# A change to a kernel

A Trainium2 kernel in Tile. Each change is traced through the code before it is run; then its result is given, and at the end why.

## The inputs

From the reference program:

~~~python
D_MODEL = 1024
BATCH = 1
SEQ = 256
DEPTH = 2
EPS = 1e-6
HEAD_DIM = 64
ATTN_PATTERNS = ((128, 1), (512, 4), (2048, 16))
N_ATTN_GROUPS = 3
HEADS_PER_GROUP = 8
N_ATTN_HEADS = N_ATTN_GROUPS * HEADS_PER_GROUP
ATTN_WIDTH = N_ATTN_HEADS * HEAD_DIM
ATTN_OUT_WIDTH = HEADS_PER_GROUP * HEAD_DIM
ROPE_THETA = 10000.0
SSD_WIDTH = 2 * D_MODEL
SSD_HEAD_DIM = 64
SSD_HEADS = SSD_WIDTH // SSD_HEAD_DIM
SSD_GROUPS = 8
SSD_HEADS_PER_GROUP = SSD_HEADS // SSD_GROUPS
SSD_STATE = 128
SSD_CHUNK = 128
SSD_CONV = 4
SSD_XBC_WIDTH = SSD_WIDTH + 2 * SSD_GROUPS * SSD_STATE
LRU_BLOCKS = 16
LRU_BLOCK_WIDTH = 80
LRU_WIDTH = LRU_BLOCKS * LRU_BLOCK_WIDTH
LRU_CONV = 4
LRU_C = 8.0
N_BRANCHES = 3
IN_SPLITS = (ATTN_WIDTH, ATTN_WIDTH, ATTN_WIDTH, SSD_WIDTH, SSD_XBC_WIDTH, SSD_HEADS,
             LRU_WIDTH, LRU_WIDTH, N_BRANCHES * D_MODEL)
IN_COLS = sum(IN_SPLITS)
MOE_GROUPS = 4
EXPERTS_PER_GROUP = 8
N_EXPERTS = MOE_GROUPS * EXPERTS_PER_GROUP
TOP_K = 2
~~~

The reference program's inputs, by name, type and shape:

~~~text
x: float32 [1, 256, 1024]
c: float32 [1, 1024]
positions: int32 [1, 256]
ada_w: float32 [2, 1024, 6144]
ada_b: float32 [2, 6144]
norm1_g: float32 [2, 1024]
norm2_g: float32 [2, 1024]
w_in: float32 [2, 1024, 16416]
ssd_conv_w: float32 [2, 4, 4096]
ssd_conv_b: float32 [2, 4096]
ssd_dt_bias: float32 [2, 32]
ssd_a_log: float32 [2, 32]
ssd_d: float32 [2, 32]
ssd_norm_g: float32 [2, 2048]
lru_conv_w: float32 [2, 4, 1280]
lru_conv_b: float32 [2, 1280]
lru_w_r: float32 [2, 16, 80, 80]
lru_b_r: float32 [2, 1280]
lru_w_i: float32 [2, 16, 80, 80]
lru_b_i: float32 [2, 1280]
lru_lambda: float32 [2, 1280]
w_br_attn: float32 [2, 512, 1024]
w_br_ssd: float32 [2, 2048, 1024]
w_br_lru: float32 [2, 1280, 1024]
w_out: float32 [2, 1024, 1024]
router_wg: float32 [2, 1024, 4]
router_bg: float32 [2, 4]
router_we: float32 [2, 1024, 4, 8]
router_be: float32 [2, 4, 8]
exp_w_gate: float32 [2, 32, 1024, 512]
exp_w_up: float32 [2, 32, 1024, 512]
exp_w_down: float32 [2, 32, 512, 1024]
final_g: float32 [1024]
~~~

## The kernel

This version passes the check below. Parts that the changes do not touch are left out, as marked.

~~~python
import math
from collections import deque
from contextlib import ExitStack, nullcontext
import numpy as np
import concourse.bass as bass
import concourse.tile as tile
from concourse import mybir
F32 = mybir.dt.float32
F32R = mybir.dt.float32r
I32 = mybir.dt.int32
AF = mybir.ActivationFunctionType
OP = mybir.AluOpType
AX = mybir.AxisListType
DEPTH = 2
EPS = 1e-6
NEG = -1e30
CAP = 64
SSD_EVERY = 4
N_PAGES, N_HALF = 41, 10
DENSE, BRANCH, OUT, MOE, MOE_END = (4, 8), (99, 9), (99, 3), (99, 4), (99, 18)
Q0, K0, V0, Z0, X0, DT0, LG0, LX0, MG0 = 0, 1536, 3072, 4608, 6656, 10752, 10784, 12064, 13344
def _chunks():
    ch = []
    def put(kind, i, c0, n=512):
        ch.append((kind, i, [(c0, c0 + n)]))
    b0, c0 = X0 + 2048, X0 + 3072
    for s in range(2):
        put("B", s, b0 + 512 * s)
        put("C", s, c0 + 512 * s)
        put("X", 2 * s, X0 + 1024 * s)
        put("X", 2 * s + 1, X0 + 1024 * s + 512)
    for g in range(3):
        put("v", g, V0 + 512 * g)
    for hp in range(4):
        for kind, base in (("q", Q0), ("k", K0)):
            ch.append((kind, hp, [(base + (8 * g + 2 * hp + j) * 64 + 32 * e, base + (8 * g + 2 * hp + j) * 64 + 32 * e + 32)
                                  for e in range(2) for g in range(3) for j in range(2)]))
    for i in range(4):
        put("z", i, Z0 + 512 * i)
    for n in range(2):
        put("m", (n, 1), MG0 + 1024 + 512 * n)
    put("lx", 0, LX0)
    put("lx", 1, LX0 + 512)
    ch.append(("lxg", 0, [(LX0 + 1024, LX0 + 1280), (LG0, LG0 + 256)]))
    put("lg", 0, LG0 + 256)
    put("lg", 1, LG0 + 768)
    for b in (0, 2):
        for n in range(2):
            put("m", (n, b), MG0 + 1024 * b + 512 * n)
    return ch
CHUNKS = _chunks()
CHUNK_W = [sum(hi - lo for lo, hi in pieces) for _, _, pieces in CHUNKS]
CHUNK_AT = [1024 * sum(CHUNK_W[:i]) for i in range(len(CHUNKS) + 1)]
def _straddles(i):
    return 0 < i < 10 and (128 * i) % 80 != 0
LRU_B = [0]
for _i in range(10):
    LRU_B.append(LRU_B[-1] + (4 if _straddles(_i) else 2))
_COLS = {}
_nc = 0
# ... lines 61 to 64 left out
NCOL = _nc
MODC = _COLS["cw"][0]
_CONST = {}
def _consts():
    i = np.arange(128)
    parts = []
    def put(name, a):
        off = sum(p.shape[1] for p in parts)
        _CONST[name] = (off, off + a.shape[1])
        parts.append(np.ascontiguousarray(a, dtype=np.float32))
    le = (i[:, None] <= i[None, :]).astype(np.float32)
    put("ident", np.eye(128))
    put("le", le)
    put("ones", np.ones((128, 1)))
    put("gt", 1.0 - le)
    put("sel", i[:, None] % 32 == 0)
    put("fold", i[:, None] % 32 == np.arange(32)[None, :])
    put("freq", np.broadcast_to((np.float32(10000.0) ** (-np.arange(32, dtype=np.float32) / np.float32(32)))[None],
# ... lines 83 to 92 left out
CONSTS = _consts()
EARLY = _CONST["mask"][0]
def bc(ap, shape):
    return ap.to_broadcast(shape)
class Pages:
    def __init__(self, pool, n):
        self.pool, self.n, self.live, self.on_free = pool, n, 0, None
        self.peak = 0
    def get(self, shape, dtype, name):
        assert self.live < self.n, name
        self.live += 1
        self.peak = max(self.peak, self.live)
        return self.pool.tile(shape, dtype, name=name, tag="page")
    def free(self, n=1):
        self.live -= n
        if self.on_free:
            self.on_free()
class Ring:
    def __init__(self, nc, pages, loads):
        self.nc, self.pages, self.loads = nc, pages, deque(loads)
        self.ready = deque()
        self.reserve = 0
        self.ahead = 8
        pages.on_free = self.pump
        self.on = False
    def start(self):
        self.on = True
        self.pump()
    def pump(self):
        while self.on and self.loads and len(self.ready) < self.ahead and self.pages.live < self.pages.n - self.reserve:
            self.issue()
    def issue(self):
        shape, src = self.loads.popleft()
        t = self.pages.get(shape, F32, "w")
        self.last = self.nc.sync.dma_start(t, src).ins
        self.ready.append(t)
    def take(self):
        if not self.ready:
            self.issue()
        t = self.ready.popleft()
        self.pump()
        return t
class Side:
    def __init__(self):
        self.clock, self.threads = 0, []
    def add(self, gen):
        self.threads.append([self.clock, gen])
    def tick(self, most=3):
        self.clock += 1
        n = 0
        for t in list(self.threads):
            if n >= most:
                break
            if t[0] <= self.clock:
                n += 1
                try:
                    t[0] = self.clock + next(t[1])
                except StopIteration:
                    self.threads.remove(t)
    def drain(self, keep=0):
        while len(self.threads) > keep:
            self.tick(99)
def trunk(tc, a, out, dbg=None):
    nc = tc.nc
    ctx = ExitStack()
    with ctx:
        cpool = ctx.enter_context(tc.tile_pool(name="const", bufs=1))
        small = ctx.enter_context(tc.tile_pool(name="small", bufs=1))
        ppool = ctx.enter_context(tc.tile_pool(name="pages", bufs=N_PAGES))
        psum = ctx.enter_context(tc.tile_pool(name="ps", bufs=1, space=bass.MemoryType.PSUM))
        Trunk(tc, nc, a, out, cpool, small, ppool, psum, dbg).run()
class Trunk:
    def __init__(self, tc, nc, a, out, cpool, small, ppool, psum, dbg):
        self.tc, self.nc, self.a, self.out = tc, nc, a, out
        self.cpool, self.small, self.psum = cpool, small, psum
        self.dbg = dbg
        self.pages = Pages(ppool, N_PAGES)
        self.side = Side()
        self.nmain = 0
        self.nsplit = 0
        self.on_pool = False
        self.table_op = None
    def dump(self, name, ap):
        if self.dbg and name in self.dbg:
            self.nc.gpsimd.dma_start(self.dbg[name], ap)
    def const(self, name):
        lo, hi = _CONST[name]
        return self.cn[:, lo:hi]
    def col(self, l, name):
        lo, hi = _COLS[name]
        if lo < MODC:
            return self.modc[:, l, lo:hi]
        assert l == self.cols_of
        return self.cols[:, lo - MODC:hi - MODC]
    def k(self, shape, name, bufs=2, dtype=F32):
        return self.small.tile(shape, dtype, name=name, tag=name, bufs=bufs)
    def half(self, shape, name, dtype=F32):
        return self.small.tile(shape, dtype, name=name, tag="half", bufs=N_HALF)
    def warm(self, f, after):
        t = self.k([128, 1], "warm", 1)
        self.act(t, after, f, scale=0.0)
    def pm(self):
        t = self.psum.tile([128, 512], F32, name="pm", tag="pm", bufs=4)
        return t
    def ps(self):
        t = self.psum.tile([128, 512], F32, name="pside", tag="pside", bufs=4)
        return t
    def after(self, ins):
        return self.tc.issue_after(ins) if ins else nullcontext()
    def mm(self, o, l, r, start=True, stop=True):
        return self.nc.tensor.matmul(o, l, r, start=start, stop=stop, skip_group_check=True)
    def mm3(self, o, lh, ll, rh, rl, start, stop):
        self.mm(o, lh, rh, start, False)
        self.mm(o, lh, rl, False, False)
        self.mm(o, ll, rh, False, stop)
    def tr(self, o, i):
        self.nc.tensor.transpose(o, i, self.ident)
    def act(self, o, i, f, chain=False, **kw):
        if not chain and f in (AF.Copy, AF.Identity, AF.Square):
            self.nc.scalar.activation(out=o, in_=i, func=f, **kw)
            return
        with self.after(self.table_op):
            self.table_op = self.nc.scalar.activation(out=o, in_=i, func=f, **kw).ins
    def copy(self, o, i):
        self.nc.scalar.activation(out=o, in_=i, func=AF.Copy)
    def tt(self, o, x, y, op):
        self.nc.vector.tensor_tensor(out=o, in0=x, in1=y, op=op)
    def ts(self, o, x, s1, op0, s2=None, op1=None):
        if op1 is None:
            self.nc.vector.tensor_scalar(o, x, s1, None, op0=op0)
        else:
            self.nc.vector.tensor_scalar(o, x, s1, s2, op0=op0, op1=op1)
    def stt(self, o, x, s, y, op0, op1):
        self.nc.vector.scalar_tensor_tensor(out=o, in0=x, scalar=s, in1=y, op0=op0, op1=op1)
    def rmax(self, o, x):
        self.nc.vector.tensor_reduce(out=o, in_=x, axis=AX.X, op=OP.max)
    def rsum(self, o, x):
        self.nc.vector.tensor_reduce(out=o, in_=x, axis=AX.X, op=OP.add)
    def split_act(self, hi, lo, src, n=None):
        self.copy(hi, src)
        self.tt(lo, src, hi.bitcast(F32), OP.subtract)
    def run(self):
        nc, a = self.nc, self.a
        self.cn = self.cpool.tile([128, CONSTS.shape[1]], F32, name="cn")
        self.modc = self.cpool.tile([128, DEPTH, MODC], F32, name="modc")
        self.x = [self.pages.get([128, 1024], F32, f"x{b}") for b in range(2)]
        cT = self.cpool.tile([128, 8], F32, name="cT")
        pos = self.cpool.tile([128, 2], I32, name="pos")
        nc.scalar.dma_start(cT, a["c"])
        for b in range(2):
            nc.scalar.dma_start(self.x[b], a["x"][b * 128:(b + 1) * 128])
        nc.scalar.dma_start(self.modc, a["modc"])
        nc.scalar.dma_start(self.cn[:, 0:EARLY], a["consts"][:, 0:EARLY])
        nc.gpsimd.dma_start(pos, a["positions"])
        self.load_cols(0)
        self.ident = self.const("ident")
        self.eps = self.cpool.tile([128, 1], F32, name="eps")
        nc.vector.memset(self.eps, EPS)
        self.ler = self.cpool.tile([128, 128], F32R, name="ler")
        self.oner = self.cpool.tile([128, 1], F32R, name="oner")
        self.gtr = self.cpool.tile([128, 128], F32R, name="gtr")
        self.acol = [self.cpool.tile([128, 32], F32, name=f"acol{l}") for l in range(DEPTH)]
        ca = self.k([128, 8], "ca", 1)
        self.act(ca, cT, AF.Silu)
        self.c32 = self.cpool.tile([128, 8, 32], F32, name="c32")
        nc.vector.tensor_copy(self.c32, bc(ca[:, :, None], [128, 8, 32]))
        self.filler = {}
        jobs = self.jobs = [self.layer_jobs(l) for l in range(DEPTH)]
        loads = []
        for l in range(DEPTH):
            for phase in jobs[l]:
                loads += [j.loads[q] for j, q in phase if q is not None]
            for j in self.filler[l]:
                loads += j.loads
            loads += self.expert_loads(l)
        self.ring = Ring(nc, self.pages, loads)
        self.dense_claim()
        self.ring.reserve, self.ring.ahead = 6, 99
        self.ring.start()
        with self.after(self.ring.last):
            nc.sync.dma_start(self.cn[:, EARLY:], a["consts"][:, EARLY:])
        self.pos_in = pos
        for l in range(DEPTH):
            self.layer(l, jobs[l])
        self.final()
    def load_cols(self, l):
        self.cols = self.k([128, NCOL - MODC], "cols", 1)
        self.rows = self.k([128, 100], "rows", 1)
        self.nc.gpsimd.dma_start(self.cols, self.a["cols"][l])
        self.nc.gpsimd.dma_start(self.rows, self.a["rows"][l])
        self.cols_of = l
    def rope_tables(self, pos):
        nc = self.nc
        pf = self.k([128, 2], "pf", 1)
        nc.vector.tensor_copy(pf, pos)
        self.cos = self.cpool.tile([128, 2, 32], F32, name="cos")
        self.sin = self.cpool.tile([128, 2, 32], F32, name="sin")
        self.nsin = self.cpool.tile([128, 2, 32], F32, name="nsin")
        ang = self.k([128, 2, 32], "ang", 1)
        kk = self.k([128, 2, 32], "angk", 1)
        for b in range(2):
            self.ts(ang[:, b], self.const("freq"), pf[:, b:b + 1], OP.mult)
        big = 12582912.0
        self.ts(kk, ang, 1.0 / (2 * math.pi), OP.mult, big, OP.add)
        self.ts(kk, kk, big, OP.subtract)
        c1 = 6.28125
        c2 = 0.0019350051879882812
        c3 = 2 * math.pi - c1 - c2
        for c in (c1, c2, c3):
            self.stt(ang, kk, -c, ang, OP.mult, OP.add)
        self.ts(ang, ang, math.pi - 1e-6, OP.min, -(math.pi - 1e-6), OP.max)
        self.act(self.sin, ang, AF.Sin)
        self.stt(kk, ang, -1.0, ang, OP.mult, OP.max)
        self.ts(kk, kk, -1.0, OP.mult, math.pi / 2, OP.add)
        self.act(self.cos, kk, AF.Sin)
        self.ts(self.nsin, self.sin, -1.0, OP.mult)
    def ada_job(self, l, n, kind, i):
        return Job(self, "ada", [([128, 2, 512], self.a["ada_w"][l, n, q]) for q in range(4)], (l, n, kind, i))
    def gate_page(self, l, i):
        g = self.gate[l, i] = self.pages.get([128, 1024], F32, "gate")
        src = self.a["ada_b"][l:l + 1, (2 + 3 * i) * 1024:(3 + 3 * i) * 1024]
        self.nc.gpsimd.dma_start(g, bass.AP(tensor=src.tensor, offset=src.offset, ap=[[0, 128], [1, 1024]]))
    def ada_finish(self, job):
        l, n, kind, i = job.arg
        co = self.half([128, 512], "cond")
        p = job.banks[0] if kind == "c" and l == self.l == 0 and i < 16 else self.ps()
        if kind == "g":
            self.copy(co, job.banks[0])
            if i == 0:
                self.gate_page(l, 0)
            g = self.gate[l, i // 2]
            self.mm(p, bc(self.const("sel"), [128, 128]), co)
            o = g[:, (i % 2) * 512:(i % 2) * 512 + 512]
            self.tt(o, p, o, OP.add)
            return
        self.nc.vector.transpose(out=co, in_=job.banks[0])
        for b in range(4):
            self.mm(p[32 * b:32 * b + 32, 0:4], self.const("fold"), co.rearrange("p (t b r) -> p b t r", t=4, b=4)[:, b, :, 0])
        o = self.acol[l][:, i:i + 4]
        bias = {0: "bsc1", 8: "bsh1", 16: "bsc2", 24: "bsh2"}[i - i % 8]
        b = self.col(l, bias)[:, i % 8:i % 8 + 4]
        self.tt(o, p[:, 0:4], b, OP.add)
        if i < 8 or 16 <= i < 24:
            g = self.col(l, "n1" if i < 8 else "n2")[:, i % 8:i % 8 + 4]
            self.stt(o, o, 1.0, g, OP.add, OP.mult)
    def rstd(self, o, ss, n):
        self.act(o, ss, AF.Sqrt, scale=1.0 / n, bias=self.eps)
        self.nc.vector.reciprocal(o, o)
    def square(self, b, n, ss, junk):
        self.act(junk, self.x[b][:, 512 * n:512 * n + 512], AF.Square, accum_out=ss[:, n:n + 1])
        if n == 0:
            self.ts(ss[:, 0:1], ss[:, 0:1], 1.0 / 1024, OP.mult, EPS, OP.add)
    def rms(self, ss):
        r = self.k([128, 1], "rs", 4)
        self.act(r, ss[:, 1:2], AF.Sqrt, scale=1.0 / 1024, bias=ss[:, 0:1])
        self.nc.vector.reciprocal(r, r)
        return r
    def norm(self, b, junk):
        ss = self.k([128, 2], "ss", 4)
        for n in range(2):
            self.square(b, n, ss, junk[:, 512 * n:512 * n + 512])
        return self.rms(ss)
    def dense_claim(self):
        self.hT, self.hh, self.hl = [[self.pages.get([128, 4, 256], d, n) for h in range(2)]
                                     for n, d in (("hT", F32), ("hh", F32R), ("hl", F32R))]
    def dense_norm(self, l):
        self.dg = []
        for b in range(2):
            d = self.half([128, 128], "dg")
            self.ts(d, self.ident, self.norm(b, self.hh[b].rearrange("p k t -> p (k t)")), OP.mult)
            self.dg.append(d)
    def dense_x(self, h):
        for kp in (2 * h, 2 * h + 1):
            p = self.ps().rearrange("p (k t) -> p k t", k=2)
            for k in range(2):
                kc = 2 * kp + k
                for b in range(2):
                    self.mm(p[:, k, b * 128:(b + 1) * 128], self.x[b][:, kc * 128:(kc + 1) * 128], self.dg[b])
            self.dense_xT[kp] = p
    def dense_T(self, l, h):
        for i in range(2):
            s = slice(2 * i, 2 * i + 2)
            self.modulate(l, 0, 2 * h + i, self.dense_xT[2 * h + i])
            self.split_act(self.hh[h][:, s], self.hl[h][:, s], self.hT[h][:, s])
            self.prepare_to(2 * h + i + 1 if l else i + 1)
        self.pages.free()
    def modulate(self, l, which, kp, p):
        gs = self.acol[l][:, 16 * which:16 * which + 8]
        sh = self.acol[l][:, 16 * which + 8:16 * which + 16]
        for k in range(2):
            kc = 2 * kp + k
            o = self.hT[kc // 4][:, kc % 4]
            if k:
                self.act(o, p[:, k], AF.Identity, scale=gs[:, kc:kc + 1], bias=sh[:, kc:kc + 1])
            else:
                self.ts(o, p[:, k], gs[:, kc:kc + 1], OP.mult, sh[:, kc:kc + 1], OP.add)
    def x_T(self, kp, xn):
        p = self.ps().rearrange("p (k t) -> p k t", k=2)
        for k in range(2):
            kc = 2 * kp + k
            for b in range(2):
                self.tr(p[:, k, b * 128:(b + 1) * 128], xn[b][:, kc * 128:(kc + 1) * 128])
        return p
    def router_start(self, l):
        gs, sh = self.acol[l][:, 16:24], self.acol[l][:, 24:32]
        wr = self.k([128, 8, 36], "wr", 1)
        self.nc.gpsimd.dma_start(wr, self.a["w_router"][l])
        yield 1
        p = self.ps()
        for kc in range(8):
            self.mm(p[:, 0:36], bc(sh[:, kc:kc + 1], [128, 128]), wr[:, kc], kc == 0, kc == 7)
        self.rbias = self.k([128, 36], "rbias", 1)
        self.tt(self.rbias, p[:, 0:36], self.rows[:, 64:100], OP.add)
        self.tt(wr, wr, bc(gs[:, :, None], [128, 8, 36]), OP.mult)
        self.wr = wr
    def logits(self, n):
        if n == 0:
            self.lbank = self.pm()
        for kp in (2 * n, 2 * n + 1):
            p = self.x_T(kp, self.x)
            o = self.hT[kp // 2][:, 2 * (kp % 2):2 * (kp % 2) + 2]
            self.copy(o[:, 0], p[:, 0])
            self.nc.vector.tensor_copy(o[:, 1], p[:, 1])
            for k in range(2):
                kc = 2 * kp + k
                for b in range(2):
                    self.mm(self.lbank[:, b * 36:b * 36 + 36], o[:, k, b * 128:(b + 1) * 128], self.wr[:, kc], kc + b == 0, kc == 7)
    def layer_jobs(self, l):
        a = self.a
        main = []
        extra = [self.ada_job(l, n, "c", i) for i, n in ((16, 8), (20, 9), (24, 6), (28, 7))]
        if l == 0:
            extra += [self.ada_job(1, n, "c", i) for i, n in ((0, 2), (4, 3), (8, 0), (12, 1))]
        gates = [self.ada_job(l, n, "g", i) for i, n in ((0, 4), (1, 5))]
        self.filler[l] = [self.ada_job(l, n, "g", i) for i, n in ((2, 10), (3, 11))]
        for ci, (kind, i, _) in enumerate(CHUNKS):
            w = CHUNK_W[ci]
            at = a["w_in"][l:l + 1, CHUNK_AT[ci]:CHUNK_AT[ci + 1]].rearrange("o (q p k n) -> (o q) p k n", q=4, p=128, k=2)
            main.append(Job(self, "tok" if kind in "qkvm" else "feat", [([128, 2, w], at[q]) for q in range(4)], (l, kind, i), w))
            if ci == (2, 0)[l]:
                main.append(Job(self, "dt", [([128, 8, 32], a["w_dt"][l])], (l,)))
            if kind == "m":
                n, b = i
                lo, hi = {1: (0, 8), 0: (8, 10), 2: (10, 15)}[b]
                main.append(Job(self, "branch", [([128, 2, 512], a["w_br"][l, n, q]) for q in range(lo, hi)], (l, n, b)))
            if kind == "lg" and i == 1:
                main.append(Job(self, "lru", [([128, LRU_B[2 * q + 2] - LRU_B[2 * q], 128],
                                               a["lru_w"][l][:, LRU_B[2 * q]:LRU_B[2 * q + 2]]) for q in range(5)], (l,)))
            if ci >= (2, 0)[l] and extra:
                main.append(extra.pop(0))
            if kind in ("lx", "lxg", "lg") and gates:
                main.append(gates.pop(0))
        assert not extra and not gates
        loads = []
        for h in range(2):
            for n in range(2):
                loads += [([128, 2, 512], a["w_out"][l, n, 2 * h + q]) for q in range(2)]
        main.append(Job(self, "out", loads, (l,)))
        seq = [(j, q) for j in main for q in range(len(j.loads))]
        if l:
            return [seq]
        c = [[(j, q) for q in range(4)] for j in [self.ada_job(0, n, "c", i) for i, n in ((0, 2), (8, 0), (4, 3), (12, 1))]]
        B, C, X = ([(j, q) for q in range(4)] for j in (main[0], main[1], main[2]))
        return [c[0] + c[1][:3] + [(lambda: self.dense_x(0), None)] + c[1][3:],
                B[:2] + C[:1] + c[2] + c[3][:1] + [(lambda: self.dense_x(1), None)] + c[3][1:] + C[1:2] + X[:2],
                B[2:] + C[2:] + X[2:] + seq[12:]]
    def first_part(self, phases):
        l = 0
        self.dense_norm(l)
        self.rope_tables(self.pos_in)
        self.nc.vector.tensor_copy(self.ler, self.const("le"))
        self.nc.vector.tensor_copy(self.gtr, self.const("gt"))
        self.nc.vector.tensor_copy(self.oner, self.const("ones"))
        self.begin(phases[0])
        self.go_on()
        self.ring.ahead, self.ring.reserve = DENSE
        self.begin(phases[1], 0)
        self.dense_T(l, 0)
        self.go_on()
    def layer(self, l, phases):
        self.l = l
        self.dense_xT = {}
        self.layer_start(l)
        if l == 0:
            self.gate = {}
            E = mybir.EngineType
            with self.tc.manual_schedule(engines={E.PE, E.Activation, E.DVE, E.Pool}):
                self.first_part(phases)
        else:
            self.dense_norm(l)
            for h in range(2):
# ... lines 484 to 494 left out
    LEAD = 4
    def begin(self, jobs, lead=LEAD):
        self.seq, self.split_to = jobs, 0
        self.prepare_to(lead)
    def prepare_to(self, n):
        while self.split_to < min(n, len(self.seq)):
            j, q = self.seq[self.split_to]
            if q is not None:
                j.prepare(q)
            self.split_to += 1
# ... lines 505 to 529 left out
    def softplus(self, o, x, n):
        t = self.half([128, 4, n], "sp")
        u, s, q, p = (t[:, i] for i in range(4))
        self.stt(u, x, -1.0, x, OP.mult, OP.max)
        self.act(u, u, AF.Exp, scale=-1.0)
        self.ts(s, u, 2.0, OP.add)
        self.nc.vector.reciprocal(s, s)
        self.tt(s, s, u, OP.mult)
        self.tt(q, s, s, OP.mult)
# ... lines 539 to 544 left out
    def layer_start(self, l):
        self.xbc, self.yT, self.merged, self.rot = {}, {}, {}, {}
        self.lx, self.lg, self.vt = {}, {}, {}
        self.attn_left = 4
        self.ssd_left = 8
        self.dt = None
    def dt_start(self, l, bank):
        t = self.half([128, 256], "dtT")
        self.copy(t, bank[:, 0:256])
        self.side.add(self.dt_part(l, t))
    def dt_part(self, l, dT):
        yield 1
        p = self.ps()
        for b in range(2):
            self.mm(p[:, b * 32:b * 32 + 32], dT[:, b * 128:(b + 1) * 128], self.const("fold"))
        xin = self.k([128, 74], "sp_x", 1)
        rows = self.rows
# ... lines 562 to 579 left out
        p = self.ps()
        self.mm(p[:, 0:32], self.const("gt"), av[:, 0])
        self.dec = self.k([128, 32], "dec", 2)
        self.act(self.dec, p[:, 0:32], AF.Exp)
        self.dump(f"dt{l}", dt)
        self.dt = dt
    def chunk_done(self, job):
        l, kind, i = job.arg
        B = job.banks
# ... lines 589 to 631 left out
        elif kind == "m":
# ... lines 633 to 636 left out
            self.sg = sg
    def conv(self, o, src, w, b):
        self.act(o, src, AF.Identity, scale=w[:, 3:4], bias=b)
        for s in (1, 2, 3):
            self.stt(o[:, s:], src[:, :256 - s], w[:, 3 - s:4 - s], o[:, s:], OP.mult, OP.add)
    def rope(self, src, b):
        o = self.half([128, 6, 2, 32], "rot")
        t = self.half([128, 6, 2, 32], "rott")
        s4 = src[:, 0:384].rearrange("p (e h f) -> p e h f", e=2, h=6)
        self.tt(o.rearrange("p h e f -> p e h f"), s4, bc(self.cos[:, b][:, None, None, :], [128, 2, 6, 32]), OP.mult)
        self.tt(t[:, :, 0], s4[:, 1], bc(self.nsin[:, b][:, None, :], [128, 6, 32]), OP.mult)
        self.tt(t[:, :, 1], s4[:, 0], bc(self.sin[:, b][:, None, :], [128, 6, 32]), OP.mult)
        self.tt(o, o, t, OP.add)
        return o
    def attn_pair(self, l, hp):
        T = {}
# ... lines 653 to 666 left out
        sl = [slice(64 * j, 64 * j + 64) for j in range(2)]
# ... lines 668 to 688 left out
        P = [[Pa[:, j], Pb[j]] for j in range(2)]
# ... lines 690 to 699 left out
        py = self.ps()
# ... lines 701 to 724 left out
    def ssd_groups(self, l, groups):
        yield 1
        while self.dt is None:
            yield 1
        for g in groups:
            self.ssd_group(l, g)
            yield SSD_EVERY
        self.pages.free(2)
    def ssd_group(self, l, g):
        Bt = self.xbc["B", g // 4][:, g % 4]
        Ct = self.xbc["C", g // 4][:, g % 4]
        X = self.xbc["X", g // 2]
        xo = 2 * (g % 2)
        hs = slice(4 * g, 4 * g + 4)
        le = bc(self.const("le")[:, None, :], [128, 4, 128])
        L = self.pages.get([128, 2, 4, 128], F32, "L")
        D = self.pages.get([128, 1024], F32, "D")
# ... lines 742 to 745 left out
        for c in range(2):
            R = self.pages.get([128, 2, 4, 128], F32R, "R")
# ... lines 748 to 765 left out
        E = D[:, 768:1024].rearrange("p (j t) -> p j t", j=2)
# ... lines 767 to 821 left out
    def third(self, u, name, dtype=F32):
        return self.pages.get([128, 4, 256], dtype, name) if u < 2 else self.half([128, 2, 256], name, dtype)
    def lru_gates(self, l, part, w):
# ... lines 825 to 827 left out
        def x(i):
            return self.lx[i // 4][:, i % 4]
        def done(i):
            p = self.lp.pop(i)
            r, ig = self.lr[i // 4][:, i % 4], self.li[i // 4][:, i % 4]
            self.act(r, p[:, 0], AF.Sigmoid, bias=self.col(l, "lbr")[:, i:i + 1])
            self.act(ig, p[:, 1], AF.Sigmoid, bias=self.col(l, "lbi")[:, i:i + 1])
            self.act(self.lt[i // 4][:, i % 4], r, AF.Tanh, scale=self.k8[:, 0, i:i + 1])
            self.tt(ig, ig, x(i), OP.mult)
        for i in (2 * part, 2 * part + 1):
# ... lines 838 to 842 left out
            if off:
                for g in range(2):
                    wo = w[:, b0 + 2 * g + 1]
                    self.mm(p[0:64, g], wo[:, 0:64], x(i - 1), False, True)
                    self.mm(self.lp[i - 1][64:128, g], wo[:, 64:128], x(i), False, True)
            if i:
                done(i - 1)
# ... lines 850 to 853 left out
    def lru(self, l):
        sizes = [4, 4, 2]
        rp, ip, tp = self.lr, self.li, self.lt
        for i in range(10):
            r, t = rp[i // 4][:, i % 4], tp[i // 4][:, i % 4]
            self.act(r, r, AF.Exp, scale=self.k8[:, 1, i:i + 1])
            sq = self.half([128, 256], "lsq")
            self.nc.gpsimd.tensor_tensor(out=sq, in0=r, in1=r, op=OP.mult)
            self.stt(t, sq, 1.0, t, OP.add, OP.mult)
            if i % 2:
# ... lines 864 to 871 left out
        for u in range(3):
            hi, lo = self.third(u, "ylh", F32R), self.third(u, "yll", F32R)
            for t in range(sizes[u]):
                self.nc.vector.tensor_tensor_scan(tp[u][:, t], rp[u][:, t], ip[u][:, t], 0.0, OP.mult, OP.add)
            self.tt(tp[u], tp[u], self.lg[u], OP.mult)
            self.split_act(hi, lo, tp[u])
# ... lines 878 to 884 left out
    def wait(self, b):
        while b not in self.yT:
            self.side.tick(99)
        return self.yT[b]
    def branch_done(self, job):
        l, n, b = job.arg
        B = job.banks
# ... lines 892 to 894 left out
        for t in range(2):
            if b == 1:
                self.stt(mg[:, t], B[t], self.rz[:, t:t + 1], self.sg[:, t], OP.mult, OP.mult)
            else:
                self.tt(self.sg[:, t], B[t], self.sg[:, t], OP.mult)
                self.tt(mg[:, t], mg[:, t], self.sg[:, t], OP.add)
        self.pages.free()
        if n == 1:
            self.pages.free(2 * min(len(self.yT[b][0]), 2 if b == 2 else 4))
        if b == 2:
            self.dump(f"merged{l}_{n}", mg)
# ... lines 906 to 920 left out
    def out_half(self, job, n):
        g = self.gate[job.arg[0], 0]
        sl = slice(512 * n, 512 * n + 512)
        for b in range(2):
            t = self.half([128, 512], "ot")
            self.tt(t, job.banks[2 * n + b], g[:, sl], OP.mult)
            self.tt(self.x[b][:, sl], self.x[b][:, sl], t, OP.add)
        if n == 0:
            self.ss = [self.k([128, 2], "ss", 4) for b in range(2)]
        for b in range(2):
            self.square(b, n, self.ss[b], self.half([128, 512], "sq"))
        self.logits(n)
    def out_done(self, job):
        self.out_half(job, 1)
        self.pages.free(5)
    def expert_loads(self, l):
        a, out = self.a, []
        for i in range(16):
            for w, nq in (("exp_g", 4), ("exp_u", 4), ("exp_d", 4)):
                for q in range(nq):
                    for e in (2 * i, 2 * i + 1):
                        out.append(([128, 2, 512], a[w][l, e, q]))
        return out
    def route(self, l, r):
        nc = self.nc
        gl = self.k([128, 2, 4], "rgl", 1)
        le = self.k([128, 2, 4, 8], "rle", 1)
        for o, lo, hi in ((gl, 0, 4), (le.rearrange("p b g e -> p b (g e)"), 4, 36)):
            for b in range(2):
                self.stt(o[:, b], self.lbank[:, 36 * b + lo:36 * b + hi], r[b], self.rbias[:, lo:hi], OP.mult, OP.add)
        self.dump(f"lg{l}", le)
        le = le.rearrange("p b g e -> p (b g) e")
        m = self.k([128, 2, 1], "rm", 1)
        oh = self.k([128, 2, 4], "roh", 1)
        eg = self.k([128, 2, 4], "reg", 1)
        pg = self.k([128, 2, 1], "rpg", 1)
        m1 = self.k([128, 8, 1], "rm1", 1)
        m2 = self.k([128, 8, 1], "rm2", 1)
        o1 = self.k([128, 8, 8], "ro1", 1)
        o2 = self.k([128, 8, 8], "ro2", 1)
        lx = self.k([128, 8, 8], "rlx", 1)
        def first_max(o, x, mx, wts, r, n):
            t = self.k([128, r, 1], f"rfm{r}", 2)
            self.rmax(mx, x)
            yield
            self.tt(o, x, bc(mx, [128, r, n]), OP.is_equal)
            yield
            self.tt(o, o, bc(wts[:, None, :], [128, r, n]), OP.mult)
            yield
            self.rmax(t, o)
            yield
            self.tt(o, o, bc(t, [128, r, n]), OP.is_equal)
            yield
        def experts():
            yield from first_max(o1, le, m1, self.const("w8"), 8, 8)
            self.stt(lx, o1, -3e38, le, OP.mult, OP.add)
            yield
            yield from first_max(o2, lx, m2, self.const("w8"), 8, 8)
        def groups():
            yield from first_max(oh, gl, m, self.const("w4"), 2, 4)
            self.tt(eg, gl, bc(m, [128, 2, 4]), OP.subtract)
            yield
            self.act(eg, eg, AF.Exp)
            yield
            self.rsum(pg, eg)
            yield
        both = [experts(), groups()]
        while both:
            for g in list(both):
                if next(g, both) is both:
                    both.remove(g)
        r4 = lambda ap: ap.rearrange("p (b g) e -> p b g e", b=2)
        A = self.k([128, 2, 4, 8], "rA", 1, F32R)
        self.tt(lx, o1, o2, OP.add)
        self.tt(A, r4(lx), bc(oh[:, :, :, None], [128, 2, 4, 8]), OP.mult)
        Af = A.rearrange("p b g e -> p (b g e)")
        p2, p3 = self.ps(), self.ps()
        ones = bc(self.oner, [128, 128])
        self.mm(p2[:, 0:64], self.ler, Af, True, False)
        self.mm(p2[:, 32:64], ones, Af[:, 0:32], False, True)
        for b in range(2):
            self.mm(p3[:, 0:32], ones, Af[:, 32 * b:32 * b + 32], b == 0, b == 1)
        w1 = self.k([128, 2, 4], "rw1", 1)
        w2 = self.k([128, 2, 4], "rw2", 1)
        e2 = self.k([128, 8, 1], "re2", 1)
        self.tt(e2, m2, m1, OP.subtract)
        self.act(e2, e2, AF.Exp)
        self.warm(AF.Silu, e2[:, 0])
        e4 = e2.rearrange("p (b g) e -> p b (g e)", b=2)
        self.ts(w1, e4, 1.0, OP.add)
        self.tt(w1, w1, bc(pg, [128, 2, 4]), OP.mult)
        nc.vector.reciprocal(w1, w1)
        self.tt(w1, w1, oh, OP.mult)
        self.tt(w2, w1, e4, OP.mult)
        W = self.W = self.k([128, 2, 32], "rW", 1)
        r8 = lambda ap: bc(ap.rearrange("p b g -> p (b g)")[:, :, None], [128, 8, 8])
        self.tt(o1, o1, r8(w1), OP.mult)
        self.tt(o2, o2, r8(w2), OP.mult)
        self.tt(W.rearrange("p b (g e) -> p (b g) e", g=4), o1, o2, OP.add)
        self.pos = self.k([128, 2, 32], "rpos", 1)
        self.tt(self.pos.rearrange("p b e -> p (b e)"), p2[:, 0:64], Af.bitcast(F32), OP.mult)
        self.wo = self.k([128, 2, 32], "rwo", 1)
        self.most = self.k([128, 1], "rmost", 1, I32)
        mf = self.k([128, 1], "rmf", 1)
        def rest():
            self.stt(self.wo, self.pos, float(CAP) + 0.5, W, OP.is_gt, OP.mult)
            self.rmax(mf, p3[:, 0:32])
            nc.vector.tensor_copy(self.most, mf)
        return rest
    def moe(self, l):
        nc, ring, pages = self.nc, self.ring, self.pages
        xn = self.xn
        r = []
        for b in range(2):
            r.append(self.rms(self.ss[b]))
        for b in range(2):
            self.act(xn[b], self.x[b], AF.Copy, True, scale=r[b])
        self.warm(AF.Exp, r[1])
        for j in self.filler[l]:
            for q in range(4):
                j.prepare(q)
                j.product(q)
            j.finish()
        rest = self.route(l, r)
        pages.free(2)
        acol = self.acol[l]
# ... lines 1047 to 1049 left out
        def gather(i):
            SS = self.half([128, 2, 2, 128], "S")
            S, Sw = SS[:, 0], SS[:, 1]
            at = [(b, e, slice(64 * e, 64 * e + 64), self.pos[:, b, 2 * i + e:2 * i + e + 1]) for b in range(2) for e in range(2)]
            for b, e, sl, pe in at:
                self.ts(S[:, b, sl], self.const("slot"), pe, OP.is_equal)
            for b, e, sl, pe in at:
                self.ts(Sw[:, b, sl], self.const("slot"), pe, OP.is_equal, self.W[:, b, 2 * i + e:2 * i + e + 1], OP.mult)
            xe = pages.get([128, 8, 128], F32, "xe")
            for h in range(2):
# ... lines 1060 to 1064 left out
                for k in range(4):
                    kc = 4 * h + k
                    if k % 2:
                        self.act(xe[:, kc], p[:, k], AF.Identity, scale=gs[:, kc:kc + 1], bias=sh[:, kc:kc + 1])
                    else:
                        self.ts(xe[:, kc], p[:, k], gs[:, kc:kc + 1], OP.mult, sh[:, kc:kc + 1], OP.add)
            p = self.ps()
            for b in range(2):
                self.tr(p[:, b * 128:(b + 1) * 128], Sw[:, b])
            SwT = self.half([128, 2, 128], "SwT")
            nc.vector.tensor_copy(SwT.rearrange("p b t -> p (b t)"), p[:, 0:256])
            st[i] = (xe, SwT)
        def up_part(i):
# ... lines 1078 to 1089 left out
            pages.free()
            av = self.half([128, 512], "ea")
            self.act(av, pb[0], AF.Silu)
            self.tt(av, av, pb[1], OP.mult)
            return av
        def turn(av):
            p = self.ps()
            for k in range(4):
                self.tr(p[:, k * 128:(k + 1) * 128], av[:, k * 128:(k + 1) * 128])
            aT = self.half([128, 4, 128], "eaT")
            self.copy(aT.rearrange("p k s -> p (k s)"), p)
            return aT
        def down_part(i, aT, last=False):
            ye = pages.get([128, 1024], F32, "ye")
            for n in range(2):
                p = self.pm()
                for q in range(2):
# ... lines 1107 to 1111 left out
                    pages.free(2)
                sl = slice(512 * n, 512 * n + 512)
                self.tt(ye[:, sl], p, g2[:, sl], OP.mult)
                if last:
                    combine(i, ye, n)
            return ye
        def combine(i, ye, n):
            SwT = st[i][1]
            sl = slice(512 * n, 512 * n + 512)
            for b in range(2):
                p = self.ps()
                self.mm(p, SwT[:, b], ye[:, sl])
                self.tt(self.x[b][:, sl], self.x[b][:, sl], p, OP.add)
            if n:
                pages.free()
# ... lines 1127 to 1131 left out
        for i in range(16):
# ... lines 1133 to 1152 left out
            if i == 15 and l + 1 < DEPTH:
                self.on_pool = True
                self.begin(self.jobs[l + 1][-1], 2)
                self.on_pool = False
        pages.free(3)
    def overflow(self, l, xn):
        nc, tc, a = self.nc, self.tc, self.a
        flag = nc.values_load(self.most[0:1, 0:1], min_val=0, max_val=256)
        with tc.If(flag > CAP):
# ... lines 1162 to 1164 left out
            with tc.For_i(0, 32, 1) as e:
                self.table_op = None
                pw = {}
                for w in ("exp_g", "exp_u"):
                    pw[w] = [self.pm(), self.pm()]
                    for q in range(4):
                        t = self.pages.pool.tile([128, 2, 512], F32, name="ow", tag="page")
                        nc.sync.dma_start(t, a[w][l, bass.ds(e, 1), q].rearrange("o p k n -> (o p) k n"))
                        for k in range(2):
                            kc = 2 * q + k
# ... lines 1175 to 1177 left out
                for b in range(2):
                    av = self.half([128, 512], "oa")
                    self.act(av, pw["exp_g"][b], AF.Silu)
                    self.tt(av, av, pw["exp_u"][b], OP.mult)
                    p = self.ps()
                    for k in range(4):
                        self.tr(p[:, k * 128:(k + 1) * 128], av[:, k * 128:(k + 1) * 128])
                    t = self.half([128, 4, 128], "oaT")
                    self.copy(t.rearrange("p k s -> p (k s)"), p)
                    aT.append(t)
                for n in range(2):
                    pd = [self.pm(), self.pm()]
                    for q in range(2):
                        t = self.pages.pool.tile([128, 2, 512], F32, name="ow", tag="page")
                        nc.sync.dma_start(t, a["exp_d"][l, bass.ds(e, 1), 2 * n + q].rearrange("o p k n -> (o p) k n"))
                        for k in range(2):
                            kc = 2 * q + k
                            for b in range(2):
                                self.mm(pd[b], aT[b][:, kc], t[:, k], kc == 0, kc == 3)
                    sl = slice(512 * n, 512 * n + 512)
                    for b in range(2):
                        t = self.half([128, 512], "oy")
                        self.tt(t, pd[b], self.gate[l, 1][:, sl], OP.mult)
                        self.stt(self.x[b][:, sl], t, self.wo[:, b, bass.ds(e, 1)], self.x[b][:, sl], OP.mult, OP.add)
            self.pages.free(2)
    def final(self):
        nc = self.nc
        fg = self.pages.get([128, 1024], F32, "fg")
        src = self.a["final_g"]
        nc.gpsimd.dma_start(fg, bass.AP(tensor=src.tensor, offset=src.offset, ap=[[0, 128], [1, 1024]]))
        for b in range(2):
            o = self.pages.get([128, 1024], F32, "o")
            r = self.norm(b, o)
            for n in range(2):
                sl = slice(512 * n, 512 * n + 512)
                self.stt(o[:, sl], self.x[b][:, sl], r, fg[:, sl], OP.mult, OP.mult)
                nc.sync.dma_start(self.out[b * 128:(b + 1) * 128, sl], o[:, sl])
class Job:
    def __init__(self, T, kind, loads, arg, width=512):
        self.T, self.kind, self.loads, self.arg, self.width = T, kind, loads, arg, width
        self.hl = {}
    def prepare(self, q):
        T = self.T
        w = T.ring.take()
        if self.kind in ("ada", "lru", "dt"):
            self.hl[q] = w
            return
        shape = self.loads[q][0]
        hi = T.pages.get(shape, F32R, "wh")
        lo = T.pages.get(shape, F32R, "wl")
        if self.kind == "branch" and self.arg[2] == 1:
            s = T.col(self.arg[0], "sn")
            for k in range(2):
                c = s[:, 2 * q + k:2 * q + k + 1]
                T.act(hi[:, k], w[:, k], AF.Copy, scale=c)
                T.stt(lo[:, k], w[:, k], c, hi[:, k].bitcast(F32), OP.mult, OP.subtract)
        else:
            T.copy(hi, w)
            T.nsplit += 1
            eng = T.nc.gpsimd if T.nsplit % 2 == 0 or T.on_pool else T.nc.vector
            eng.tensor_tensor(out=lo, in0=w, in1=hi.bitcast(F32), op=OP.subtract)
        T.pages.free()
        self.hl[q] = (hi, lo)
    def product(self, q):
# ... lines 1242 to 1246 left out
        if self.kind == "ada":
            if q == 0:
                self.banks = [T.ps() if self.arg[0] == T.l == 0 and self.arg[2] == "c" and self.arg[3] < 16 else T.pm()]
            p, w = self.banks[0], self.hl[q]
            for k in range(2):
                kc = 2 * q + k
                r, j = divmod(kc, 4)
                T.mm(p[32 * j:32 * j + 32], T.c32[:, kc], w[:, k], r == 0, r == 1)
            T.pages.free()
            return
# ... lines 1257 to 1266 left out
        if self.kind == "feat":
            if q == 0:
                self.banks = [T.ps(), T.ps()] if self.arg == (0, "X", 0) else [T.pm(), T.pm()]
            for t in range(4):
                o = self.banks[t // 2][:, (t % 2) * 256:(t % 2) * 256 + 256]
                for k in range(2):
                    kc = 2 * q + k
                    hh, hl = T.hh[kc // 4][:, kc % 4], T.hl[kc // 4][:, kc % 4]
                    ts = slice(t * 128, t * 128 + 128)
                    T.mm3(o, hi[:, k, ts], lo[:, k, ts], hh, hl, kc == 0 and t % 2 == 0, kc == 7)
        elif self.kind == "out":
            if q == 0:
                self.banks = []
            if q in (0, 2):
                self.banks += [T.pm() if q == 0 else T.ps() for _ in range(2)]
            h, n, k0 = q // 4, (q // 2) % 2, q % 2
            yh, yl = T.wait(3 + h)
            for b in range(2):
                bs = slice(b * 128, b * 128 + 128)
                for k in range(2):
                    kc = 2 * k0 + k
                    T.mm3(self.banks[2 * n + b], yh[0][:, kc, bs], yl[0][:, kc, bs], hi[:, k], lo[:, k],
                          h == 0 and kc == 0, h == 1 and kc == 3)
            if q == 6:
                T.out_half(self, 0)
        else:
            if q == 0:
                self.banks = [T.pm(), T.pm()]
            for b in range(2):
                bs = slice(b * 128, b * 128 + 128)
                for k in range(2):
                    kc = 2 * q + k
                    if self.kind == "tok":
                        yh, yl = T.hh, T.hl
                    else:
                        yh, yl = T.wait(self.arg[2])
                    T.mm3(self.banks[b][:, 0:self.width], yh[kc // 4][:, kc % 4, bs], yl[kc // 4][:, kc % 4, bs], hi[:, k], lo[:, k],
                          kc == 0, kc == 2 * nq - 1)
        T.pages.free(2)
    def finish(self):
        T = self.T
        if self.kind in ("lru", "dt"):
            return
        {"ada": T.ada_finish, "tok": T.chunk_done, "feat": T.chunk_done, "branch": T.branch_done,
         "out": T.out_done}[self.kind](self)
def _tiles(w, rows, n):
    lead = w.shape[:-2]
    k = len(lead)
    w = w.reshape(lead + (rows // 256, 2, 128, n, 512))
    return np.ascontiguousarray(w.transpose(tuple(range(k)) + (k + 3, k, k + 2, k + 1, k + 4)))
def lay_out(inp):
    L = DEPTH
    f = {k: np.asarray(v) for k, v in inp.items()}
    def cols(v):
        return v.reshape(L, -1, 128).transpose(0, 2, 1)
# ... lines 1322 to 1328 left out
    row = np.concatenate([f["ssd_dt_bias"], f["ssd_a_log"], f["router_bg"], f["router_be"].reshape(L, 32)], axis=1)
# ... lines 1330 to 1341 left out
        at, before = slice(128 * i, 128 * i + 128), slice(128 * i - 128, 128 * i)
# ... lines 1343 to 1370 left out
def kernel(**inputs):
# ... lines 1372 to 1375 left out
    for name, arr in lay_out(inputs).items():
        arrays[f"in_{name}_dram"] = arr
        args[name] = nc.dram_tensor(f"in_{name}_dram", arr.shape, mybir.dt.from_np(arr.dtype), kind="ExternalInput").ap()
    out = nc.dram_tensor("out_0_dram", (256, 1024), F32, kind="ExternalOutput").ap()
# ... lines 1380 to 1384 left out
~~~

## The check

Each version is built for the chip and then run in the instruction-level simulator with its race detector on. The run must end, and the outputs must be finite and agree with the reference within bounds. A version can fail by a data race, a semaphore race, a deadlock, NaN or inf, wrong values, a read of memory that it has not written, or a refusal by the build. The simulator fills memory that was never written with NaN and refuses most reads of bytes that still belong to an earlier tile. Tile gives a tile its slot at its first write; tiles of one tag take their slots in the order in which the code first writes them, while other ready work may be reordered; a deadlock over slots is found when the kernel is built.

## Change 1, to the kernel above

~~~diff
--- before.py
+++ after.py
@@ -16,7 +16,7 @@
 NEG = -1e30
 CAP = 64
 SSD_EVERY = 4
-N_PAGES, N_HALF = 41, 10
+N_PAGES, N_HALF = 43, 10
 DENSE, BRANCH, OUT, MOE, MOE_END = (4, 8), (99, 9), (99, 3), (99, 4), (99, 18)
 Q0, K0, V0, Z0, X0, DT0, LG0, LX0, MG0 = 0, 1536, 3072, 4608, 6656, 10752, 10784, 12064, 13344
 def _chunks():
@@ -288,8 +288,8 @@
         self.cos = self.cpool.tile([128, 2, 32], F32, name="cos")
         self.sin = self.cpool.tile([128, 2, 32], F32, name="sin")
         self.nsin = self.cpool.tile([128, 2, 32], F32, name="nsin")
-        ang = self.k([128, 2, 32], "ang", 1)
-        kk = self.k([128, 2, 32], "angk", 1)
+        t = self.half([128, 2, 2, 32], "ang")
+        ang, kk = t[:, 0], t[:, 1]
         for b in range(2):
             self.ts(ang[:, b], self.const("freq"), pf[:, b:b + 1], OP.mult)
         big = 12582912.0
@@ -943,8 +943,12 @@
         return out
     def route(self, l, r):
         nc = self.nc
+        R = self.half([128, 8, 64], "route")
+        W, self.pos, self.wo = (R[:, i].rearrange("p (b e) -> p b e", b=2) for i in range(3))
+        self.W = W
+        le = R[:, 3].rearrange("p (b g e) -> p b g e", b=2, g=4)
+        o1, o2, lx = (R[:, i].rearrange("p (g e) -> p g e", e=8) for i in range(4, 7))
         gl = self.k([128, 2, 4], "rgl", 1)
-        le = self.k([128, 2, 4, 8], "rle", 1)
         for o, lo, hi in ((gl, 0, 4), (le.rearrange("p b g e -> p b (g e)"), 4, 36)):
             for b in range(2):
                 self.stt(o[:, b], self.lbank[:, 36 * b + lo:36 * b + hi], r[b], self.rbias[:, lo:hi], OP.mult, OP.add)
@@ -956,9 +960,6 @@
         pg = self.k([128, 2, 1], "rpg", 1)
         m1 = self.k([128, 8, 1], "rm1", 1)
         m2 = self.k([128, 8, 1], "rm2", 1)
-        o1 = self.k([128, 8, 8], "ro1", 1)
-        o2 = self.k([128, 8, 8], "ro2", 1)
-        lx = self.k([128, 8, 8], "rlx", 1)
         def first_max(o, x, mx, wts, r, n):
             t = self.k([128, r, 1], f"rfm{r}", 2)
             self.rmax(mx, x)
@@ -1012,14 +1013,11 @@
         nc.vector.reciprocal(w1, w1)
         self.tt(w1, w1, oh, OP.mult)
         self.tt(w2, w1, e4, OP.mult)
-        W = self.W = self.k([128, 2, 32], "rW", 1)
         r8 = lambda ap: bc(ap.rearrange("p b g -> p (b g)")[:, :, None], [128, 8, 8])
         self.tt(o1, o1, r8(w1), OP.mult)
         self.tt(o2, o2, r8(w2), OP.mult)
         self.tt(W.rearrange("p b (g e) -> p (b g) e", g=4), o1, o2, OP.add)
-        self.pos = self.k([128, 2, 32], "rpos", 1)
         self.tt(self.pos.rearrange("p b e -> p (b e)"), p2[:, 0:64], Af.bitcast(F32), OP.mult)
-        self.wo = self.k([128, 2, 32], "rwo", 1)
         self.most = self.k([128, 1], "rmost", 1, I32)
         mf = self.k([128, 1], "rmf", 1)
         def rest():
~~~

### Trace

1. The hunks in order, without judgement.
   - Hunk 1: `N_PAGES` goes from 41 to 43. It is `bufs` of the `ppool` pool and `n` of `Pages`. Each page is 1024 fp32, 4096 B per partition.
   - Hunk 2: `ang` and `kk` in `rope_tables` leave tags "ang" and "angk" and become `t[:, 0]` and `t[:, 1]` of one tile of tag "half" (10 slots).
   - Hunk 3: `route` opens `R = self.half([128, 8, 64], "route")`. `W`, `pos`, `wo` are rows 0 to 2, `le` is row 3, `o1`, `o2`, `lx` are rows 4 to 6. The "rle" tile goes.
   - Hunk 4: tags "ro1", "ro2", "rlx" go.
   - Hunk 5: tags "rW", "rpos", "rwo" go.

2. Space. Added: 2 × 4096 = 8192 B per partition. Removed: "ang" and "angk" 2·32·4 = 256 B each, 512 B together; seven route tiles of 64 fp32, 256 B each, 1792 B. The net is 8192 − 2304 = +5888 B. Pages after the change take 43 × 4096 = 176128 B and halves take 10 × 2048 = 20480 B, so 196608 B. The Trainium skill (SBUF) gives about 208 KiB usable, which leaves about 16,200 B for "const" and "small".
   Printed const tiles: `ler` and `gtr` 1024, `c32` 1024, three rope tables 768, `acol` 256, and about 130 of small ones: near 3.2 KB. Printed small tiles: `wr` 1152, `rows` 400, `sp_x` 296, `dec` 256, `rA` 256, and some dozens of short ones. The widths of `cn`, `modc` and `cols` depend on lines left out (`_consts` and the column table), so the total cannot be formed. No printed number shows an overrun; the margin stays an open risk.

3. Does `R` fit a half slot? 8 × 64 = 512 fp32 = 2048 B, the same as `SS` with 2·2·128 = 512. The rope tile is 2·2·32 = 128 fp32. The tag's size does not grow.

4. Rope views. `t[:, 0]` is [128, 2, 32], so `ang[:, b]` is [128, 32], matching `freq`. Writers before readers: `self.ts(ang[:, b], ...)` for b = 0 and 1 fills all of `ang` before `self.ts(kk, ang, ...)`. `kk` is fully written there, before `self.ts(kk, kk, big, OP.subtract)`. The last reader is the ACT op `self.act(self.cos, kk, AF.Sin)`. The halves live in code order at that point are the two `dg` tiles and this one, 3 of 10, and nothing later touches `t`. Closed by that last Sin.

5. Route views, shape by shape. `W`, `pos`, `wo` are [128, 2, 32] with steps 32 and 1. `W.rearrange("p b (g e) -> p (b g) e", g=4)` needs the b step 32 to equal 4 × the g step 8, and it does. `le` has steps 32, 8, 1, so both "p b (g e)" and "p (b g) e" merge. `self.pos.rearrange("p b e -> p (b e)")` merges to 64 contiguous elements. `o1`, `o2`, `lx` are [128, 8, 8] as before. Every view starts at partition 0, so the quadrant rule for two SBUF inputs is not in play.

6. First writes. `le` rows are written by four `stt` calls: gl and le for b = 0 and 1, le covering columns 0 to 31 and 32 to 63. `o1` is written by `is_equal` in `first_max` before `lx`; `o2` after `lx`. `W` is written by the `o1 + o2` add, `pos` by the product with `Af`, `wo` in `rest()`. Is any row read before its write? `self.W` is assigned early but first read in `gather`, after `route` returns. `wo` is read in `overflow`, whose guard follows `self.most` in the same `rest`. Whether `rest()` runs before `gather` or `overflow` is on left-out lines of `moe`, but the change leaves that call's place alone. Row 7 is never read. Closed: each read row keeps its former writer and order.

7. Races inside the shared tile. All writers of rows 0 to 6 (`tt`, `stt`, `rmax` inputs) are DVE instructions, and the readers in `gather` (`ts` with `pe` and `self.W[...]`) and in `overflow` (`stt`) are DVE too. The only reader that is not a DVE instruction is the debug `dump`. Tile sees accesses to the one tile `R` and adds waits by history; at worst it orders neighbouring rows more strictly. Closed.

8. Lifetime. `R` holds a half slot from the first `stt` of `route` that writes `le` until `self.wo[:, b, bass.ds(e, 1)]` in `overflow`. Through 16 trips of `moe`, many more than ten halves follow it. Would a strict rotation make tile `R`+10 wait for `R`, whose last reader comes later? Evidence about the slot rule: `self.x` are two tiles of tag "page" taken in `run` and kept to `final`, while hundreds of pages cycle through the same tag. Slots are therefore taken from what is free, and `R` just leaves nine for the others.

9. Are nine enough? Halves of the expert loop: `SS` dies within `gather`; `SwT` lives to `combine`; `ea` dies in `turn`; `eaT` dies in `down_part`. If the loop overlaps three experts at once, a count is `SS` 1, `SwT` 3, `ea` 1 or 2, `eaT` 1 or 2: 6 to 8, which fits nine. The exact loop order is left out. In `overflow` two `oaT`, one `oa` and one `oy` give at most 4 more beside `R`, with expert halves finished. The filler `cond` tiles end in `j.finish()` before `route`. `j.prepare` for the next layer at i = 15 takes pages, not halves.

10. The dynamic read. `self.wo` is now a view at offset 128 inside the row, so element (b, e) sits at 128 + 32b + e. For e = 0, b = 0 this is 128; for e = 31, b = 1 it is 191, the end of row 2. In bounds. The code already applies `bass.ds(e, 1)` to views, as in `a[w][l, bass.ds(e, 1), q]`.

11. Pages. `pump` compares `self.pages.live` with `self.pages.n - self.reserve`; both `n` and `bufs` are 43. The first fill stops at 43 − 6 = 37 live: 2 `x`, 6 dense pages and 29 loads, against 27 before. In the middle, DENSE stops at 35 live with at most 4 ready. At the end, MOE_END stops at 25 live. The free count under each reserve is unchanged, so `get`'s assert and the uncounted "ow" tiles of `overflow` see at least as much room. The prefetch order is still `loads.popleft()`. No new cycle appears.

12. Weighing. No certain fault was found. Two possible ones remain: the space total (+5888 B against an unknown remainder) as a build refusal, then slot exhaustion among nine halves on left-out loop lines. The riskiest new access is the read of `wo` in `overflow` from a tile held across the whole MoE. It is closed by that `stt` counting as an accessor of `R`, with long-held `self.x` pages showing that such a hold is allowed. The forecast is a pass.

Verdict before the run: it passes the check (chance of passing: 75 in 100).

### Result

The version deadlocked.

~~~text
DeadlockException: Deadlock detected!
Tile oa_9052 (needed by I-8957, BassTileConditionalBlock from kernel.py::1159) is waiting for a slot of tag 'half' of pool 'small' (bufs=10); only 3 of that tag's slots are held (by SwT_8748, SwT_8914, route_6392), but this control-flow block can't start until as many are free as its body uses.
If the tiles on a line above must be live at the same time, raise bufs= for their tag or give some of them another tag.
  line 1378, in kernel: with tile.TileContext(nc) as tc:
~~~

## Trying a fix

The message says that the conditional block cannot start while `SwT_8748`, `SwT_8914` and `route_6392` hold 3 of 10 "half" slots, which leaves 7. The printed body of `overflow` makes 8 half tiles: for each b one `oa` and one `oaT`, and `oy` for each n and b. A block needs its slots together, so 8 fit beside two `SwT` but not beside `R` too. `R = self.half([128, 8, 64], "route")` set this off: its `wo` is read inside the block, so its slot cannot return first. Step 9 counted 4 and took the expert halves as finished. A repair must give back at least one slot. An eleventh half costs 2048 B of unmeasured space; letting the dead `oa` tiles serve as `oy` costs nothing and cuts the body to 4.

~~~diff
--- before.py
+++ after.py
@@ -1174,6 +1174,7 @@
                                 self.mm(pw[w][b], hT[kc // 4][:, kc % 4, b * 128:(b + 1) * 128], t[:, k], kc == 0, kc == 7)
                 aT = []
+                oa = [self.half([128, 512], "oa") for b in range(2)]
                 for b in range(2):
-                    av = self.half([128, 512], "oa")
+                    av = oa[b]
                     self.act(av, pw["exp_g"][b], AF.Silu)
                     self.tt(av, av, pw["exp_u"][b], OP.mult)
@@ -1195,5 +1196,5 @@
                     sl = slice(512 * n, 512 * n + 512)
                     for b in range(2):
-                        t = self.half([128, 512], "oy")
+                        t = oa[b]
                         self.tt(t, pd[b], self.gate[l, 1][:, sl], OP.mult)
                         self.stt(self.x[b][:, sl], t, self.wo[:, b, bass.ds(e, 1)], self.x[b][:, sl], OP.mult, OP.add)
~~~

The block's printed halves fall from 8 to 4, and with the 3 held ones that makes 7 of 10. Each `oa[b]` is rewritten only after its transposes, on which the down product already depends through `aT`, so no new cycle arises; Tile orders the rewrite for n = 1 after the `stt` for n = 0. No bytes are added. Open risks are the space total of change 1, left-out halves in the block, and a later deadlock hidden by this one. A pass is likely. Chance of passing: 85 in 100.

The patched version passed the check.

The run confirms that the shortage is gone and that the space total fits with 43 pages and 10 halves; the patched version was not run on a chip. The patch cures the fault for the check and keeps the whole change. It adds an order: at n = 1 the product written to `oa[b]` must wait for the `stt` of n = 0. The printed code shows no second `tc.If` to mend.

## Why change 1 failed

A control-flow block starts only when the slots its body uses are free together; that comes from the message. Slots whose last reader stands inside the block are held until it has run, so they must be counted on top. Before the change `wo` had its own tag, "rwo", and held no half: with the same two `SwT` alive, eight slots were free, just enough for the printed body (inferred, not run separately).

On a chip. The build stops while the instructions are being ordered, so no program exists and nothing reaches a chip.

The trace in hindsight. Step 9 went wrong: "In `overflow` two `oaT`, one `oa` and one `oy` give at most 4 more beside `R`, with expert halves finished." It assumed that the body needs only what is live at once and that no `SwT` remains. Set beside `R`, the eight printed tiles make nine, leaving one slot, so two surviving halves break it. The tag "pm" shows that the total is not a strict demand everywhere, since the body makes eight of those with `bufs=4`; it is the figure that is safe to plan for.

Step 8 correctly saw that `R` lives into `overflow`, but judged it only against the expert loop. Step 12 kept slot exhaustion open, yet in the loop and not in the block. It also closed the hold of `R` too early: the `self.x` pages show that a long hold is possible, not that enough slots of tag "half" remain for the block that contains the last reader.

Step 2's open risk, the space total, is settled by the run: the patched version keeps 43 pages and 10 halves and builds.

To carry over. When a tile whose last reader is inside a control-flow block, such as a `tc.If`, moves to a tag which the block's body also uses, add up every tile of the tag that the body makes, not only those live at once, and compare with the slots free while the tile is held. A sum that does not fit is a warning and no proof of a deadlock, as "pm" shows; to be safe, reuse dead tiles in the body or add a slot.
